# A change to a kernel

A Trainium2 kernel in raw Bass. Each change is traced through the code before it is run; then its result is given, and at the end why.

## The inputs

From the reference program:

~~~python
D_MODEL = 1024
BATCH = 1
SEQ = 256
DEPTH = 2
N_MIXERS = 4
EPS = 1e-6
Q_BLOCK = 128
CHUNK = 128
MLA_HEADS = 8
MLA_NOPE = 128
MLA_ROPE = 64
MLA_V = 128
MLA_Q_LORA = 384
MLA_KV_LORA = 256
ROPE_THETA = 10000.0
DIFF_HEADS = 8
DIFF_HD = D_MODEL // (2 * DIFF_HEADS)
MLSTM_HEADS = 8
MLSTM_QK = D_MODEL // 2 // MLSTM_HEADS
MLSTM_V = D_MODEL // MLSTM_HEADS
RET_HEADS = D_MODEL // 256
RET_QK = 256
RET_V = 2 * D_MODEL // RET_HEADS
FFN_HIDDEN = 2816
CONV_W = 3
DEPTH_2 = 1
HEAD_DIM = 64
MOBA_HEADS = 8
MOBA_BLOCK = 256
MOBA_TOPK = 3
DSA_HEADS = 8
DSA_MAX_TOPK = 256
IDX_HEADS = 8
IDX_DIM = 64
N_GROUPS = 4
EXPERTS_PER_GROUP = 8
N_EXPERTS = N_GROUPS * EXPERTS_PER_GROUP
EXPERT_TOPK = 2
EXPERT_FF = 512
DISPATCH_BLOCK = 256
Q_CHUNK = 128
RMS_EPS = 1e-6
NEG = -1e30
MOBA_WIDTH = MOBA_HEADS * HEAD_DIM
DSA_WIDTH = DSA_HEADS * HEAD_DIM
IDX_SCALE = (IDX_HEADS * IDX_DIM) ** -0.5
IN_COLS = sum(IN_SIZES)
SPLIT_POINTS = tuple(int(v) for v in np.cumsum(IN_SIZES)[:-1])
def setup_inputs(seed=0):
    out = dict(first_inputs(seed))
    for name, value in second_inputs(seed + 1).items():
        if name != "x":
            out[name + "_2"] = value
    return out
def setup_inputs(seed=0):
    import zlib
    import numpy as np
    out = dict(_drawn_inputs(seed))
    spreads = {}
    factors = {'ffn_conv_b': 3.262,
     'diff_subln_g': 3.859,
     'g_mix_2': 4.96,
     'g_ffn_2': 4.033,
     'b_group_2': 8.0,
     'b_expert_2': 8.0,
     'g_final_2': 2.836}
    for name, (base, spread) in spreads.items():
        noise = np.random.default_rng([zlib.crc32(name.encode()), seed]).standard_normal(out[name].shape)
        drawn = base * np.exp(spread * noise) if base else spread * noise
        out[name] = __import__('jax').numpy.asarray(drawn.astype(out[name].dtype))
    for name, factor in factors.items():
        out[name] = (out[name] * factor).astype(out[name].dtype)
    return out
~~~

## The kernel

This version passes the check below. Parts that the changes do not touch are left out, as marked.

~~~python
from contextlib import ExitStack
import numpy as np
import concourse.bass as bass
from concourse import mybir
F32 = mybir.dt.float32
F32R = mybir.dt.float32r
I32 = mybir.dt.int32
ALU = mybir.AluOpType
ACT = mybir.ActivationFunctionType
AX = mybir.AxisListType.X
P = 128
S = 256
NT = S // P
D = 1024
KT = D // P
# ... lines 16 to 21 left out
HD = 64
# ... lines 23 to 29 left out
NE, EF = 32, 512
NG, EPG = 4, 8
CAP = 64
ROUNDS = S // CAP
NP = NE // 2
PIECE = 2048
# ... lines 36 to 43 stand in the diff
C_COS = C_CAUS + NT * S
C_SIN = C_COS + NT * HD
C_END = C_SIN + NT * HD
def constants():
# ... lines 48 to 83 left out
    G, g = {}, 0
# ... lines 85 to 97 left out
        G[name] = g
        g += n
    G["diff_v"], G["ga"], G["pa"] = G["diff_att"] + 4, G["moba_att"] + 2, G["dsa_att"] + 2
    W, w = {}, 0
# ... lines 102 to 107 left out
        W[name] = w
        w += n
    return G, W
def build(nc, A, cst, out):
    G, W = plan()
    ctx = ExitStack()
    with ctx:
        def sb(name, shape, dt=F32):
            return ctx.enter_context(nc.sbuf_tensor(name, shape, dt))
        def sem(name):
            return ctx.enter_context(nc.semaphore(name))
        bank = [ctx.enter_context(nc.psum_tensor(f"bank{b}", [P, 512], F32)) for b in range(8)]
        with nc.sbuf_tensor("raw", [P, RING, PIECE], F32) as raw, \
# ... lines 121 to 127 stand in the diff
        convT = sb("convT", [P, 2, 4, 2, FT])
        gpre, gpost = sb("gpre", [P, D]), sb("gpost", [P, D])
        wr = sb("wr", [P, KT, NG + NE])
        br = sb("br", [P, NG + NE])
# ... lines 132 to 141 stand in the diff
            return room[:, at:at + n]
        def r3(ap, **k):
            return ap.rearrange("p (a b) -> p a b", **k)
        qT, kT = r3(view(0, 2048), b=S), r3(view(2048, 2048), b=S)
# ... lines 146 to 169 left out
        mtmp = r3(view(2048, 2048), b=512)
        fbuf = [[view((3 * b + x) * S, S) for x in range(3)] for b in range(4)]
        cpar = view(24 * S, 64).rearrange("p (a b c) -> p a b c", a=4, b=2)
        XgT = r3(view(0, KT * P), b=P)
# ... lines 174 to 187 stand in the diff
        w8 = rb[:, 0:8]
        r_top = [rb[:, 8 + 2 * n:10 + 2 * n] for n in range(5)]
        r_dif = [r3(rb[:, 24:32], b=NG), r3(rb[:, 32:48], b=EPG)]
        r_exp = [r3(rb[:, 48:56], b=NG), r3(rb[:, 56:72], b=EPG)]
# ... lines 192 to 194 left out
        bank_full = [sem(f"bank_full{b}") for b in range(8)]
        bank_moved = [sem(f"bank_moved{b}") for b in range(8)]
        arrived = [[sem(f"arrived{c}_{a}") for a in range(2)] for c in range(SLOTS)]
        halves_used = sem("halves_used")
        piece_here = [sem(f"piece_here{b}") for b in range(RING)]
        high_ready, low_ready, pieces_used = sem("high_ready"), sem("low_ready"), sem("pieces_used")
        x_high = sem("x_high")
        gpre_here, gpost_here = sem("gpre_here"), sem("gpost_here")
        s_const, s_tables, s_rows, s_x, s_gains, s_mla = (
            sem(n) for n in ("s_const", "s_tables", "s_rows", "s_x", "s_gains", "s_mla"))
        vec = sem("vec")
        h_ready, h_squares = sem("h_ready"), sem("h_squares")
        eps_set, sums_ready, guessed = sem("eps_set"), sem("sums_ready"), sem("guessed")
        xn_ready = sem("xn_ready")
        down_squares, down_ready = sem("down_squares"), sem("down_ready")
        roped = sem("roped")
        post_squares = sem("post_squares")
        neg_max, exped, probs = sem("neg_max"), sem("exped"), sem("probs")
        o_ready, scored, mixed_ready = sem("o_ready"), sem("scored"), sem("mixed_ready")
        lam_dots, lam_exps = sem("lam_dots"), sem("lam_exps")
        up_full, centre, conv_done = sem("up_full"), sem("centre"), sem("conv_done")
        conv_step, g_squared, g_inner, tanhed, g_half, hid_high, hid_ready = (
            sem(n) for n in ("conv_step", "g_squared", "g_inner", "tanhed", "g_half", "hid_high", "hid_ready"))
# ... lines 218 to 242 stand in the diff
        cos = r3(cs[:, C_COS:C_COS + NT * HD], b=HD)
        sin = r3(cs[:, C_SIN:C_SIN + NT * HD], b=HD)
        WIDTH = [PIECE] * W["end"]
        for name, widths in [("dq", [5 * QL, 3 * QL]), ("dkv", [6 * (KVL + MR), 2 * (KVL + MR)]),
# ... lines 247 to 250 left out
        HALVES = [(t, q) for q in range(2) for t in range(NT)]
        block = ctx.enter_context(nc.Block())
        @block.sync
        def _(sp):
            def load(p, moves, turn=0):
                if p >= RING:
                    sp.wait_ge(low_ready, p - RING + 1 + TURN * turn)
                for dst, src in moves:
                    sp.dma_start(dst, src).then_inc(piece_here[p % RING], 16)
# ... lines 260 to 276 left out
            for t in range(NT):
                sp.dma_start(h[:, t, :], A["x"][0, t * P:t * P + P, :]).then_inc(s_x, 16)
            sp.dma_start(cs[:, C_ID:C_ID + P], cst[:, C_ID:C_ID + P]).then_inc(s_const, 16)
# ... lines 280 to 284 left out
            sp.dma_start(cs[:, P:], cst[:, P:]).then_inc(s_tables, 16)
            sp.dma_start(gpost[:, 0:QL], A["mla_q_norm_g"][0].partition_broadcast(P)).then_inc(s_mla, 16)
            sp.dma_start(gpost[:, QL:QL + KVL], A["mla_kv_norm_g"][0].partition_broadcast(P)).then_inc(s_mla, 16)
# ... lines 288 to 294 left out
            weights(W["ukv"], A["mla_w_ukv"][0], [(0, 2, 1024 * n, 1024) for n in range(2)])
            pre_gains(1, A["norm_g"][0, 2])
            post_gains(0, A["norm_g"][0, 1])
            sp.dma_start(lamp[:, :, :].rearrange("p a b -> p (a b)"),
# ... lines 299 to 306 stand in the diff
                w = A["ffn_w_up"][l].rearrange("(k p) (a n) -> p k a n", p=P, a=2)
                d = raw[:, p % RING, :].rearrange("p (k a n) -> p k a n", a=2, n=P)
                load(p, [(d[:, :, a], w[:, :, a, bass.ds(j * P, P)]) for a in range(2)], turn)
            def ffn_down(p, l, m, turn=0):
# ... lines 311 to 352 left out
                    post_gains(4, A["g_final_2"])
            for x, at in [("a", 3656), ("b", 4680)]:
                for n in range(2):
                    weights(W["g" + x] + 2 * n, w_in[:, at + 512 * n:at + 512 * n + 512], two)
# ... lines 357 to 391 stand in the diff
                pool.wait_ge(high_ready, p + 1 + TURN * turn)
                pool.tensor_tensor(low[:, p % PARTS, 0:n], raw[:, p % RING, 0:n], high[:, p % PARTS, 0:n],
                                   ALU.subtract).then_inc(low_ready, 1)
            p = 0
# ... lines 396 to 407 left out
        def _(pe):
            owed = [0]
            def behind(ins):
                if owed[0]:
                    ins.then_inc(pieces_used, owed[0])
                owed[0] = 0
            def begin(g):
                if g >= 8:
                    moved(pe, g - 8)
                return bank[g % 8]
            def end(ins, g):
                ins.then_inc(bank_full[g % 8], 1)
            def product(out_, a, b, start, stop):
                first = pe.matmul(out_, a[0], b[0], start=start, stop=False)
# ... lines 422 to 433 left out
            def x_transposed(name, site):
                for q in range(2):
                    for t in range(NT):
                        pe.wait_ge(xn_ready, 4 * site + 2 * q + t + 1)
                        transposes(G[name] + 2 * q + t, [xn[:, t, P * k:P * k + P] for k in range(4 * q, 4 * q + 4)])
# ... lines 439 to 447 stand in the diff
                if k == 4:
                    while late:
                        moved(pe, late.pop(0))
            def by_token(g0, p0, x, k_counts, widths, order=None):
# ... lines 452 to 456 left out
                for n, ks in enumerate(k_counts):
                    p = p0 + n
                    pe.wait_ge(low_ready, p + 1)
                    w = parts(p, ks, sum(widths))
                    for ct in sorted(cols, key=lambda ct: group[ct]):
                        c, t = ct
                        at = sum(widths[:c])
                        for k in range(ks):
                            k_tile(k0 + k)
                            first, ins = product(bank[group[ct] % 8][:, 0:widths[c]],
# ... lines 467 to 474 left out
            def by_feature(g, ws, x, kt):
                b = begin(g)
                for n, w in enumerate(ws):
                    for k in range(kt):
                        k_tile(k)
                        first, ins = product(b[:, n * S:n * S + S], [y[:, k] for y in w], [y[:, k, :] for y in x],
# ... lines 481 to 594 left out
            def ffn(l):
                b = W[f"ffn{l}"]
                n0 = l * FT
                def up(p, j, turn=0):
                    pe.wait_ge(low_ready, p + 1 + TURN * turn)
                    w = [y[:, p % PARTS, :].rearrange("p (k a n) -> p k a n", a=2, n=P) for y in (high, low)]
                    for a in range(2):
                        for k in range(KT):
                            k_tile(k)
                            first, ins = product(bank[j % 4][:, a * S:a * S + S], [y[:, k, a, :] for y in w],
# ... lines 605 to 608 left out
                def down(p, j, n, turn=0, start=False, stop=False):
                    pe.wait_ge(low_ready, p + 1 + TURN * turn)
                    w = parts(p, 2, D)
                    for x in range(2):
                        pe.wait_ge(hid_ready, n + (n0 + 1 + x))
                        for t in range(NT):
                            for hf in range(2):
                                first, ins = product(bank[4 + 2 * t + hf][:, :],
# ... lines 617 to 700 left out
            def halves(ap):
# ... lines 702 to 717 left out
            for t in range(NT):
                pe.wait_ge(mixed_ready, t + 1)
                for q in range(2):
                    transposes(G["mix_t"] + 2 * t + q, [siga[:, t, P * k:P * k + P] for k in range(4 * q, 4 * q + 4)])
# ... lines 722 to 728 stand in the diff
            for t in range(NT):
                b = begin(G["router"] + t)
                for k in range(KT):
                    k_tile(k)
# ... lines 733 to 739 stand in the diff
            pe.matmul(b[:, NE:2 * NE], one, mask[:, 0, :], start=True, stop=False)
            pe.matmul(b[:, NE:2 * NE], tri, mask[:, 1, :], start=False, stop=True)
            pe.matmul(b[:, 2 * NE:3 * NE], one, mask[:, 0, :], start=True, stop=False)
            end(pe.matmul(b[:, 2 * NE:3 * NE], one, mask[:, 1, :], start=False, stop=True), G["pos"])
            moved(pe, G["pos"])
            def gather(n, first=0, last=KT, frees=0):
                if first == 0:
                    pe.wait_ge(sel_ready, 1 + n)
                for k in range(first, last):
                    for t in range(NT):
                        ins = pe.matmul(bank[2 + k // 4][:, P * (k % 4):P * (k % 4) + P],
                                        xn[:, t, P * k:P * k + P], Sel[:, t].rearrange("p e c -> p (e c)"),
# ... lines 752 to 793 stand in the diff
                    if k == 0 and last:
                        ins.then_inc(halves_used, 2)
# ... lines 796 to 839 stand in the diff
            def high_of(p, n=PIECE, turn=0):
                act.wait_ge(piece_here[p % RING], 32 * (p // RING + 1) + 32 * (TURN // RING) * turn)
                if p >= PARTS:
                    act.wait_ge(pieces_used, p - PARTS + 1 + TURN * turn)
                act.activation(high[:, p % PARTS, 0:n], raw[:, p % RING, 0:n], ACT.Copy).then_inc(high_ready, 1)
# ... lines 845 to 848 left out
            def squares(dst, src, junk, done):
                act.activation(junk, src, ACT.Square, accum_out=dst).then_inc(done, 1)
            def h_sums(site):
                for t in range(NT):
                    if site == 0:
                        act.wait_ge(s_x, 32)
                    else:
                        act.wait_ge(h_ready, 2 * (site - 1) + t + 1)
                    squares(st[:, t:t + 1], h[:, t, :], xn[:, t, :], h_squares)
                act.wait_ge(h_squares, 2 * site + 2)
                guess(st[:, 16:18], st[:, 0:2], D)
            def guess(dst, sums, width):
                act.activation(dst, sums, ACT.Abs_reciprocal_sqrt, bias=eps_t[:, 0:1],
                               scale=1.0 / width).then_inc(guessed, 1)
            loads = [0]
            def load_table(func):
                loads[0] += 1
                act.activation(eps_t[:, loads[0]:loads[0] + 1], eps_t[:, 0:1], func)
# ... lines 867 to 893 left out
            def attention(name, scale, biased, output, between=None):
                heads, maps, _ = STAGES[name]
                sc, tr, ou, _ = attention_groups(name, G[name])
                for s in range(heads + 3):
                    c = s % 2
                    if s < heads:
# ... lines 900 to 902 left out
                        for j in range(maps):
                            for t in range(NT):
                                src = sc_sb[:, c, j, t, :] if biased else bank[sc[s, 0] % 8][:, t * S:t * S + S]
# ... lines 906 to 1073 left out
            split(W["pb"] + 3)
            high_tiles("mix_t", TILE_HALVES, 4)
            split(W["end"])
            h_sums(5)
# ... lines 1078 to 1085 stand in the diff
            def pair(n):
                act.wait_ge(h1_full, 1 + n)
                act.activation(silu, bank[0][:, :], ACT.Silu).then_inc(silu_ready, 1)
                act.wait_ge(hidT_full, 1 + n)
# ... lines 1090 to 1104 stand in the diff
            def link(ins):
                steps[0] += 1
                ins.then_inc(vec, 1)
                dve.wait_ge(vec, steps[0])
            def refined(dst, src, width=D, n=2):
                v2, a = st[:, 32:32 + n], st[:, 48:48 + n]
                dve.tensor_scalar(v2, src, -0.5 / width, -0.5 * EPS, ALU.mult, ALU.add)
                guesses[0] += 1
                dve.wait_ge(guessed, guesses[0])
                link(dve.tensor_tensor(a, dst, dst, ALU.mult))
                link(dve.tensor_tensor(a, a, v2, ALU.mult))
                link(dve.scalar_tensor_tensor(dst, a, 1.5, dst, ALU.add, ALU.mult))
# ... lines 1117 to 1119 left out
            def blocks(ap, n):
                return ap[:, 0:n * P].rearrange("p (a b) -> p a b", b=P)
# ... lines 1122 to 1128 left out
                    ins = dve.scalar_tensor_tensor(low_, src, scale, high_, ALU.mult, ALU.subtract)
                ins.then_inc(bank_moved[g % 8], 1)
            def low_tiles(name, order, n, first=0, scale=None):
                for i, (t, q) in enumerate(order):
# ... lines 1133 to 1146 stand in the diff
            def post(site, banks, ring_groups):
                dve.wait_ge(gpost_here, 16 * (site + 1))
                for n, b in enumerate(banks):
                    t, hf = divmod(n, 2)
                    dve.wait_ge(post_squares, 4 * site + n + 1)
# ... lines 1152 to 1156 left out
                sums = st[:, 2:6].rearrange("p (t h) -> p t h", h=2)
                dve.tensor_tensor(st[:, 18:20], sums[:, :, 0], sums[:, :, 1], ALU.add).then_inc(sums_ready, 1)
                dve.wait_ge(sums_ready, site + 1)
# ... lines 1160 to 1162 left out
                for t in range(NT):
                    dve.scalar_tensor_tensor(h[:, t, :], xn[:, t, :], st[:, 16 + t:17 + t], h[:, t, :],
                                             ALU.mult, ALU.add).then_inc(h_ready, 1)
            rotations = {}
            def rope(g, t, nh, dst=None, done=roped, off=0):
                if rotations:
                    last = rotations["last"]
# ... lines 1170 to 1172 left out
                src = bank[g % 8][:, off:off + nh * HD].rearrange("p (h two d) -> p h two d", two=2, d=32)
# ... lines 1174 to 1189 left out
            def attention(name, scale, bias=None, output=None, between=None):
                heads, maps, _ = STAGES[name]
                sc, tr, ou, _ = attention_groups(name, G[name])
                for s in range(heads + 4):
                    if s < heads:
                        c = s % 2
                        for j in range(maps):
                            g = sc[s, j]
                            full(dve, g)
                            src = bank[g % 8][:, :].rearrange("p (t k) -> p t k", t=NT)
                            if bias:
# ... lines 1201 to 1204 left out
                                src = sc_sb[:, c, j]
# ... lines 1206 to 1383 left out
            for t in range(NT):
# ... lines 1385 to 1392 left out
                dve.tensor_tensor(siga[:, t, :], siga[:, t, :],
                                  mtmp[:, 2 * t:2 * t + 2, :].rearrange("p a b -> p (a b)"), ALU.add).then_inc(mixed_ready, 1)
            low_tiles("mix_t", TILE_HALVES, 4)
            for t in range(NT):
                for hf in range(2):
                    g = G["hyb_o"] + 2 * t + hf
                    full(dve, g)
                    x = h[:, t, 512 * hf:512 * hf + 512]
# ... lines 1401 to 1407 stand in the diff
                dve.tensor_copy(xT[:, 4:8, t * P:t * P + P], blocks(bank[g % 8], 4)).then_inc(bank_moved[g % 8], 1)
            link(dve.tensor_scalar(w8, cs[:, C_IOTA:C_IOTA + 8], -1.0, 8.0, ALU.mult, ALU.add))
            for t in range(NT):
                g = G["router"] + t
                full(dve, g)
                dve.tensor_tensor(lg[:, t, :], bank[g % 8][:, 0:NG + NE], br[:, :], ALU.add).then_inc(bank_moved[g % 8], 1)
# ... lines 1414 to 1422 left out
            minus_max(r_dif[0], lg[:, :, 0:NG], r_top[0], NG).then_inc(logits_max, 1)
# ... lines 1424 to 1457 left out
            link(dve.scalar_tensor_tensor(posm, bank[g % 8][:, 0:2 * NE].rearrange("p (t e) -> p t e", t=NT), 1.0, mask,
                                          ALU.add, ALU.mult))
            link(dve.tensor_scalar(posm, posm, -1.0, None, ALU.add))
            dve.tensor_reduce(st[:, 25:26], bank[g % 8][:, 2 * NE:3 * NE], AX, ALU.max).then_inc(bank_moved[g % 8], 1)
# ... lines 1462 to 1517 stand in the diff
        "b_expert_2", "w1_2", "w3_2", "w2_2", "g_final_2"]
def kernel(**inputs):
    import concourse.bacc as _bacc
# ... lines 1521 to 1533 left out
~~~

## The check

Each version is built for the chip and then run in the instruction-level simulator with its race detector on. The run must end, and the outputs must be finite and agree with the reference within bounds. A version can fail by a data race, a semaphore race, a deadlock, NaN or inf, wrong values, a read of memory that it has not written, or a refusal by the build. The simulator fills memory that was never written with NaN and refuses most reads of bytes that still belong to an earlier tile.

## Change 1, to the kernel above

~~~diff
--- before.py
+++ after.py
@@ -36,8 +36,9 @@
 RING = 4
 PARTS = 4
 TURN = 12
-SLOT = 4096
-SLOTS = 6
+HALF = 2048
+SLOTS = 8
+TURN_PAIRS = 4
 C_ID, C_TRI, C_ONE, C_IOTA = 0, 128, 256, 384
 C_DIST = 448
 C_CAUS = C_DIST + NT * S
@@ -121,7 +122,7 @@
                 nc.sbuf_tensor("high", [P, PARTS, PIECE], F32R) as high, \
                 nc.sbuf_tensor("low", [P, PARTS, PIECE], F32R) as low:
             pass
-        ring = sb("ring", [P, SLOTS, SLOT])
+        ring = sb("ring", [P, 3 * RING, HALF])
         cs = sb("cs", [P, C_END])
         prow = sb("prow", [P, 5, P])
         subT = sb("subT", [P, 1])
@@ -132,10 +133,12 @@
         lamp = sb("lamp", [P, 4, HD])
         h = sb("h", [P, NT, D])
         xn = sb("xn", [P, NT, D])
-        xh, xl = sb("xh", [P, KT, S], F32R), sb("xl", [P, KT, S], F32R)
+        with nc.sbuf_tensor("xh", [P, KT, S], F32R) as xh, nc.sbuf_tensor("xl", [P, KT, S], F32R) as xl:
+            pass
+        xspare = sb("xspare", [P, 2, HALF])
         hh, hl = sb("hh", [P, 4, S], F32R), sb("hl", [P, 4, S], F32R)
         st = sb("st", [P, 64])
-        eps_t = sb("eps_t", [P, 8])
+        eps_t = sb("eps_t", [P, 9])
         att = sb("att", [P, 4, 2, 2, 2])
         room = sb("room", [P, 11648])
         def view(at, n):
@@ -174,14 +177,15 @@
         hid = view(1024, EF)
         silu = view(1536, EF)
         hidT = r3(view(2048, EF), b=P)
-        ysb = view(2560, D)
-        Sel = view(3584, NT * 2 * CAP).rearrange("p (t e c) -> p t e c", t=NT, e=2)
-        SelG = view(3840, NT * 2 * CAP).rearrange("p (t e c) -> p t e c", t=NT, e=2)
-        SgT = r3(view(4096, NT * P), b=P)
-        gate, posm, mask = (r3(view(4352 + 64 * n, NT * NE), b=NE) for n in range(3))
-        lg = r3(view(4608, NT * 36), b=36)
-        rb = view(4700, 512)
-        xT = r3(view(8192, 2048), b=S)
+        Sel = view(2560, NT * 2 * CAP).rearrange("p (t e c) -> p t e c", t=NT, e=2)
+        selT = sb("selT", [P, 2, NT, P], F32R)
+        yh, yl = (y[:, :, :].rearrange("p a b -> p (a b)") for y in (hh, hl))
+        gate, posm, mask = (r3(view(10240 + 64 * n, NT * NE), b=NE) for n in range(3))
+        lg = r3(view(10432, NT * 36), b=36)
+        rb = view(10504, 512)
+        gpair = r3(view(11016, NT * 2), b=2)
+        gslot = view(11020, 1)
+        xT = r3(view(6144, 2048), b=S)
         flag = sb("flag", [P, 1], I32)
         wi, top8 = sb("wi", [P, NT, 8]), sb("top8", [P, NT, 8])
         ss_o, rs_o = sb("ss_o", [P, 16]), sb("rs_o", [P, 16])
@@ -218,25 +222,35 @@
         params_set, ffn_full = sem("params_set"), sem("ffn_full")
         logits_max, logits_exp, mask_ready, flag_ready = (
             sem(n) for n in ("logits_max", "logits_exp", "mask_ready", "flag_ready"))
-        sel_ready, selg_ready, xg_full, xg_ready, h1_full, h3_full, silu_ready, hidden_ready = (
-            sem(n) for n in ("sel_ready", "selg_ready", "xg_full", "xg_ready", "h1_full", "h3_full",
-                             "silu_ready", "hidden_ready"))
-        hidT_full, hidT_ready, sgT_full, sgT_ready, y_full, y_ready, pos_step, moe_full = (
-            sem(n) for n in ("hidT_full", "hidT_ready", "sgT_full", "sgT_ready", "y_full", "y_ready",
+        sel_ready, xg_full, xg_ready, h1_full, h3_full, silu_ready, hidden_ready = (
+            sem(n) for n in ("sel_ready", "xg_full", "xg_ready", "h1_full", "h3_full", "silu_ready", "hidden_ready"))
+        hidT_full, hidT_ready, selT_full, selT_ready, y_full, y_high, y_low, pos_step, moe_full = (
+            sem(n) for n in ("hidT_full", "hidT_ready", "selT_full", "selT_ready", "y_full", "y_high", "y_low",
                              "pos_step", "moe_full"))
-        zeros_ready = sem("zeros_ready")
-        out_ready, stored = sem("out_ready"), sem("stored")
+        rounds_done = sem("rounds_done")
+        last_added, last_squares, last_sums, gained = (
+            sem(n) for n in ("last_added", "last_squares", "last_sums", "gained"))
+        out_ready, stored = [sem(f"out_ready{t}") for t in range(NT)], sem("stored")
         def full(eng, g):
             eng.wait_ge(bank_full[g % 8], g // 8 + 1)
         def moved(eng, g):
             eng.wait_ge(bank_moved[g % 8], g // 8 + 1)
-        def slot(c, k, n):
-            return ring[:, c, 0:k * n].rearrange("p (k n) -> p k n", k=k)
+        tail = [(W["end"] - RING + x) % RING for x in range(RING)]
+        halves = [[view(8192, HALF), view(4096, HALF)]]
+        halves += [[ring[:, tail[2 * x + a]] for a in range(2)] for x in range(2)]
+        halves += [[ring[:, RING * (1 + a) + b] for a in range(2)] for b in tail]
+        halves += [[xspare[:, a] for a in range(2)]]
+        def slot_of(j, x, e):
+            return (6 * j + 2 * x + e) % SLOTS, (6 * j + 2 * x + e) // SLOTS
+        def rows_of(j, x, e, k, n):
+            a, k = divmod(k, HALF // n)
+            return halves[slot_of(j, x, e)[0]][a][:, n * k:n * k + n]
         def parts(p, k, n):
             return [x[:, p % PARTS, 0:k * n].rearrange("p (k n) -> p k n", k=k) for x in (high, low)]
-        def have(eng, c, a, turn):
+        def have(eng, j, x, a, four):
             for e in range(2):
-                eng.wait_ge(arrived[c + e][a], 16 * turn + 16)
+                c, turn = slot_of(j, x, e)
+                eng.wait_ge(arrived[c][a], 48 * four + (16 * turn + 16))
         ident = cs[:, C_ID:C_ID + P]
         caus = r3(cs[:, C_CAUS:C_CAUS + NT * S], b=S)
         dist = r3(cs[:, C_DIST:C_DIST + NT * S], b=S)
@@ -299,8 +313,8 @@
                          A["diff_lambda"][0].rearrange("a b -> (a b)").partition_broadcast(P)).then_inc(s_gains, 16)
             sp.dma_start(br[:, 0:NG], A["b_group_2"][0].partition_broadcast(P)).then_inc(s_gains, 16)
             sp.dma_start(br[:, NG:], A["b_expert_2"][0].partition_broadcast(P)).then_inc(s_gains, 16)
-            sp.dma_start(wr[:, :, 0:NG], A["w_group_2"][0].rearrange("(k p) n -> p k n", p=P)).then_inc(s_gains, 16)
-            sp.dma_start(wr[:, :, NG:], A["w_expert_2"][0].rearrange("(k p) n -> p k n", p=P)).then_inc(s_gains, 16)
+            sp.dma_start(wr[:, :, 0:NG], A["w_group_2"][0].rearrange("(p k) n -> p k n", p=P)).then_inc(s_gains, 16)
+            sp.dma_start(wr[:, :, NG:], A["w_expert_2"][0].rearrange("(p k) n -> p k n", p=P)).then_inc(s_gains, 16)
             def square(p, w):
                 weights(p, w, [(k, 2, 0, D) for k in range(0, w.shape[0] // P, 2)])
             def ffn_up(p, l, j, turn=0):
@@ -357,35 +371,42 @@
             for x in "ab":
                 square(W["p" + x], A[f"w_proj_{x}_2"][0])
             square(W["wout"], A["w_out_2"][0])
-            def pair(i, turn, first=False):
-                for x, (name, k, n) in enumerate([("w1_2", KT, EF), ("w3_2", KT, EF), ("w2_2", 4, D)]):
-                    w = A[name][0].rearrange("e (k p) n -> p e k n", p=P)
-                    for a in range(2):
-                        for e in range(2):
-                            c = 2 * x + e
-                            if not first:
-                                if e == 0:
-                                    sp.wait_ge(halves_used, 4 * x + 2 * a + 2 + (turn - 1) * 2 * SLOTS)
-                            elif c == 0 and a == 0:
-                                sp.wait_ge(low_ready, W["end"])
-                            elif c == 2 and a == 0:
-                                sp.wait_ge(pieces_used, W["end"])
-                            sp.dma_start(slot(c, k, n)[:, a * k // 2:(a + 1) * k // 2],
-                                         w[:, bass.ds(2 * i + e, 1), a * k // 2:(a + 1) * k // 2, :].rearrange(
-                                             "p e k n -> p (e k) n")).then_inc(arrived[c][a], 16)
-            pair(0, 0, first=True)
-            with sp.Fori(1, NP) as i:
-                pair(i, i)
+            def vacated(c, a):
+                if c == 0:
+                    sp.wait_ge(mixed_ready, 1)
+                elif c < 3:
+                    sp.wait_ge(low_ready, W["end"] - RING + 2 * (c - 1) + a + 1)
+                else:
+                    sp.wait_ge(pieces_used, W["end"] - RING + min(c - 3, RING - 1) + 1)
+            def four_pairs(i, four, begins=False):
+                for j in range(TURN_PAIRS):
+                    for x, name in enumerate(["w1_2", "w3_2", "w2_2"]):
+                        w = A[name][0].rearrange("e (p k) n -> p e (k n)", p=P)
+                        for a in range(2):
+                            for e in range(2):
+                                c, turn = slot_of(j, x, e)
+                                if begins and turn == 0:
+                                    vacated(c, a)
+                                elif e == 0:
+                                    sp.wait_ge(halves_used, 48 * four + (4 * (3 * j + x - SLOTS // 2) + 2 * a + 2))
+                                sp.dma_start(halves[c][a].unsqueeze(1),
+                                             w[:, bass.ds(8 * i + (2 * j + e), 1),
+                                               a * HALF:a * HALF + HALF]).then_inc(arrived[c][a], 16)
+            four_pairs(0, 0, begins=True)
+            with sp.Fori(1, NP // TURN_PAIRS) as i:
+                four_pairs(i, i)
             sp.wait_ge(flag_ready, 1)
             over = sp.value_load(flag[0:1, 0:1], min_val=0, max_val=1)
             with sp.If(over):
                 with sp.Fori(1, ROUNDS) as r:
-                    with sp.Fori(0, NP) as i:
-                        pair(i, r * NP + i)
-            for t in range(NT):
-                sp.wait_ge(out_ready, t + 1)
-                sp.dma_start(out[0, t * P:t * P + P, :], xn[:, t, :]).then_inc(stored, 16)
-            sp.wait_ge(stored, 16 * NT)
+                    with sp.Fori(0, NP // TURN_PAIRS) as i:
+                        four_pairs(i, r * (NP // TURN_PAIRS) + i)
+            for n in range(2):
+                for t in range(NT):
+                    sp.wait_ge(out_ready[t], n + 1)
+                    sp.dma_start(out[0, t * P:t * P + P, 512 * n:512 * n + 512],
+                                 xn[:, t, 512 * n:512 * n + 512]).then_inc(stored, 16)
+            sp.wait_ge(stored, 32 * NT)
         @block.gpsimd
         def _(pool):
             def lows(p, n=PIECE, turn=0):
@@ -439,9 +460,9 @@
                 for t in range(NT):
                     moved(pe, G[name] + t)
                 late.extend([G[name] + 2, G[name] + 3])
-            def keep_clock(n, b):
+            def keep_clock(n, b, x=xh):
                 for _ in range(n):
-                    pe.matmul(b[:, :], xh[:, 0, 0:P], xh[:, 0:2, :], start=True, stop=True)
+                    pe.matmul(b[:, :], x[:, 0, 0:P], x[:, 0:2, :], start=True, stop=True)
             WAIT = 32
             late = []
             def k_tile(k):
@@ -722,7 +743,7 @@
             for g in range(4):
                 moved(pe, G["mix_t"] + g)
             square_out("hyb_o", W["wout"], X)
-            keep_clock(12, begin(G["x5"]))
+            keep_clock(12, begin(G["x5"]), hl)
             x_transposed("x5", 5)
             pe.wait_ge(s_gains, 16 * 5)
             pe.wait_ge(s_tables, 16)
@@ -733,7 +754,7 @@
                     ins = pe.matmul(b[:, 0:NG + NE], xT[:, k, t * P:t * P + P], wr[:, k, :], start=k == 0, stop=k == KT - 1)
                 end(ins, G["router"] + t)
             b = begin(G["pos"])
-            keep_clock(24, b)
+            keep_clock(24, b, hl)
             pe.wait_ge(mask_ready, 1)
             tri, one = cs[:, C_TRI:C_TRI + P], cs[:, C_ONE:C_ONE + P]
             pe.matmul(b[:, 0:NE], tri, mask[:, 0, :], start=True, stop=True)
@@ -752,42 +773,51 @@
                                         start=t == 0, stop=t == NT - 1)
                         if k == 0 and t == 0 and frees:
                             ins.then_inc(halves_used, frees)
+                    if k == 3 and first == 0 and frees:
+                        pe.wait_ge(selT_ready, n)
                     if k % 4 == 3:
                         ins.then_inc(xg_full, 1)
-            def scatter(n, frees=0):
-                pe.wait_ge(sgT_ready, 1 + n)
-                pe.wait_ge(y_ready, 2 + 2 * n)
-                for t in range(NT):
-                    for hf in range(2):
-                        ins = pe.matmul(bank[4 + 2 * t + hf][:, :], SgT[:, t, :], ysb[:, 512 * hf:512 * hf + 512],
-                                        start=False, stop=False)
-                        if t == 0 and hf == 0 and frees:
+            def select_transposed(n, frees):
+                pe.wait_ge(xg_ready, 2 + 2 * n)
+                for e in range(2):
+                    for t in range(NT):
+                        ins = pe.matmul(bank[3][CAP * e:CAP * e + CAP, 0:2], Sel[:, t, e, :], gpair[:, t, :],
+                                        start=t == 0, stop=t == NT - 1)
+                        if e == 0 and t == 0:
                             ins.then_inc(halves_used, frees)
-            def pair(n, turn, first=False, opens=False, last=False):
+                for t in range(NT):
+                    ins = pe.transpose(bank[3][:, P * (1 + t):P * (2 + t)], Sel[:, t].rearrange("p e c -> p (e c)"), ident)
+                ins.then_inc(selT_full, 1)
+            def scatter(n, hf, odd, start=False, stop=False):
+                pe.wait_ge(y_high, 1 + hf + 2 * n)
+                pe.wait_ge(y_low, 1 + hf + 2 * n)
+                for t in range(NT):
+                    for x, y in enumerate((yh, yl)):
+                        ins = pe.matmul(bank[4 + 2 * t + hf][:, :], selT[:, odd, t, :], y[:, 512 * hf:512 * hf + 512],
+                                        start=start and x == 0, stop=stop and x == 1)
+                    if stop:
+                        ins.then_inc(moe_full, 1)
+            def pair(n, j, four, first=False, opens=False, last=False, start=False, stop=False):
                 pe.wait_ge(xg_ready, 1 + 2 * n)
-                if not first:
-                    pe.wait_ge(y_ready, 2 * n)
-                    pe.wait_ge(sgT_ready, n)
                 for x, done in enumerate((h1_full, h3_full)):
                     if x and not opens:
-                        scatter(n - 1, frees=2)
+                        for hf in range(2):
+                            scatter(n - 1, hf, (j - 1) % 2, start=start)
                     for k in range(KT):
                         if k == 4 and x == 0:
                             pe.wait_ge(xg_ready, 2 + 2 * n)
                         if k % 4 == 0:
-                            have(pe, 2 * x, k // 4, turn)
+                            have(pe, j, x, k // 4, four)
                         for e in range(2):
                             ins = pe.matmul(bank[x][CAP * e:CAP * e + CAP, :], XgT[:, k, CAP * e:CAP * e + CAP],
-                                            slot(2 * x + e, KT, EF)[:, k, :], start=k == 0, stop=k == KT - 1)
-                            if e == 0 and (k == 4 or k == 0 and (opens if x else not first)):
+                                            rows_of(j, x, e, k, EF), start=k == 0, stop=k == KT - 1)
+                            if k == 3 and e == 1 or k == 0 and e == 0 and x == 0 and not first:
                                 ins.then_inc(halves_used, 2)
                     ins.then_inc(done, 1)
+                    if x == 0:
+                        select_transposed(n, 2)
                 if not last:
                     gather(n + 1, 0, 6, frees=2)
-                if first:
-                    pe.wait_ge(zeros_ready, 1)
-                    for b in range(4, 8):
-                        pe.matmul(bank[b][:, :], hh[:, 0, 0:P], hh[:, 0:2, :], start=True, stop=False)
                 pe.wait_ge(hidden_ready, 1 + n)
                 for k in range(4):
                     ins = pe.transpose(bank[0][:, P * k:P * k + P], hid[:, P * k:P * k + P], ident)
@@ -796,44 +826,41 @@
                 ins.then_inc(hidT_full, 1)
                 if not last:
                     gather(n + 1, 6, KT)
+                    pe.wait_ge(xg_ready, 3 + 2 * n)
                 pe.wait_ge(hidT_ready, 1 + n)
-                have(pe, 4, 0, turn)
-                have(pe, 4, 1, turn)
-                for hf in range(2):
-                    if hf == 1:
-                        pe.wait_ge(selg_ready, 1 + n)
-                        for t in range(NT):
-                            ins = pe.transpose(bank[0][:, P * t:P * t + P],
-                                               SelG[:, t].rearrange("p e c -> p (e c)"), ident)
-                        ins.then_inc(sgT_full, 1)
-                        if not last:
-                            pe.wait_ge(xg_ready, 4 + 2 * n)
-                    for k in range(4):
+                for k in range(4):
+                    if k % 2 == 0:
+                        have(pe, j, 2, k // 2, four)
+                    for hf in range(2):
                         for e in range(2):
                             ins = pe.matmul(bank[1 + hf][CAP * e:CAP * e + CAP, :], hidT[:, k, CAP * e:CAP * e + CAP],
-                                            slot(4 + e, 4, D)[:, k, 512 * hf:512 * hf + 512],
+                                            rows_of(j, 2, e, k, D)[:, 512 * hf:512 * hf + 512],
                                             start=k == 0, stop=k == 3)
-                            if hf == 1 and k == 2 and e == 0:
-                                ins.then_inc(halves_used, 2)
-                    ins.then_inc(y_full, 1)
-            gather(0)
-            pair(0, 0, first=True, opens=True)
-            with pe.Fori(1, NP - 1) as i:
-                pair(i, i)
-            pair(NP - 1, NP - 1, last=True)
-            scatter(NP - 1)
+                        if k == 3:
+                            ins.then_inc(y_full, 1)
+                    if k == 1:
+                        ins.then_inc(halves_used, 2)
+                if last:
+                    for hf in range(2):
+                        scatter(n, hf, j % 2, stop=stop)
+            def one_round(base, fours, first=False):
+                gather(base)
+                for j in range(TURN_PAIRS):
+                    pair(base + j, j, fours, first=first and j == 0, opens=j == 0, start=first and j == 1)
+                with pe.Fori(1, NP // TURN_PAIRS - 1) as i:
+                    for j in range(TURN_PAIRS):
+                        pair(base + TURN_PAIRS * i + j, j, fours + i)
+                for j in range(TURN_PAIRS):
+                    i = NP // TURN_PAIRS - 1
+                    pair(base + (TURN_PAIRS * i + j), j, fours + i, last=j == TURN_PAIRS - 1, stop=first)
             pe.wait_ge(flag_ready, 1)
             over = pe.value_load(flag[0:1, 0:1], min_val=0, max_val=1)
+            one_round(0, 0, first=True)
             with pe.If(over):
                 with pe.Fori(1, ROUNDS) as r:
-                    gather(r * NP)
-                    pair(r * NP, r * NP, opens=True)
-                    with pe.Fori(1, NP - 1) as i:
-                        pair(r * NP + i, r * NP + i)
-                    pair(r * NP + (NP - 1), r * NP + (NP - 1), last=True)
-                    scatter(r * NP + (NP - 1))
-            for b in range(4, 8):
-                pe.matmul(bank[b][:, :], hh[:, 0, 0:P], hh[:, 0:2, :], start=False, stop=True).then_inc(moe_full, 1)
+                    one_round(r * NP, r * (NP // TURN_PAIRS))
+                pe.matmul(bank[3][:, 0:2], Sel[:, 0].rearrange("p e c -> p (e c)"), gpair[:, 0, :], start=True,
+                          stop=True).then_inc(rounds_done, 1)
         @block.scalar
         def _(act):
             ready = [0]
@@ -1078,8 +1105,6 @@
             for t in range(NT):
                 tiles(G["x5"] + t, xT, t, 4)
             load_table(ACT.Exp)
-            act.activation(hh[:, 0:2, :], cs[:, 0:2 * S].rearrange("p (a b) -> p a b", b=S), ACT.Copy,
-                           scale=0.0).then_inc(zeros_ready, 1)
             for n in range(2):
                 act.wait_ge(logits_max, n + 1)
                 act.activation(r_exp[n], r_dif[n], ACT.Exp).then_inc(logits_exp, 1)
@@ -1090,15 +1115,25 @@
                 act.activation(hidT.rearrange("p a b -> p (a b)"), bank[0][:, :], ACT.Copy).then_inc(hidT_ready, 1)
                 for hf in range(2):
                     act.wait_ge(y_full, 2 * n + (1 + hf))
-                    act.activation(ysb[:, 512 * hf:512 * hf + 512], bank[1 + hf][:, :], ACT.Copy).then_inc(y_ready, 1)
+                    act.activation(yh[:, 512 * hf:512 * hf + 512], bank[1 + hf][:, :], ACT.Copy).then_inc(y_high, 1)
+            act.wait_ge(flag_ready, 1)
+            over = act.value_load(flag[0:1, 0:1], min_val=0, max_val=1)
             with act.Fori(0, NP) as i:
                 pair(i)
-            act.wait_ge(flag_ready, 1)
-            over = act.value_load(flag[0:1, 0:1], min_val=0, max_val=1)
             with act.If(over):
                 with act.Fori(NP, ROUNDS * NP) as n:
                     pair(n)
-            h_sums(6)
+            load_table(ACT.Abs_reciprocal_sqrt)
+            for n, (t, hf) in enumerate(HALVES):
+                act.wait_ge(last_added, n + 1)
+                squares(st[:, 2 + 2 * t + hf:3 + 2 * t + hf], h[:, t, 512 * hf:512 * hf + 512],
+                        view(512 * n, 512), last_squares)
+            act.wait_ge(last_sums, 1)
+            guess(st[:, 16:18], st[:, 18:20], D)
+            act.wait_ge(gained, 5)
+            for hf in range(2):
+                x = xn[:, 1, 512 * hf:512 * hf + 512]
+                act.activation(x, x, ACT.Copy, scale=st[:, 17:18]).then_inc(out_ready[1], 1)
         @block.vector
         def _(dve):
             steps = [0]
@@ -1133,14 +1168,18 @@
                     g = G[name] + i
                     x = [y[:, first + n * q:first + n * q + n, t * P:t * P + P] for y in (xl, xh)]
                     low_part(g, x[0], x[1], blocks(bank[g % 8], n), scale)
-            def normed(site):
+            def normed(site, by_rows=False):
                 dve.wait_ge(h_squares, 2 * site + 2)
                 refined(st[:, 16:18], st[:, 0:2])
                 dve.wait_ge(gpre_here, 16 * (site + 1))
                 for t, q in HALVES:
                     x = slice(512 * q, 512 * q + 512)
-                    dve.scalar_tensor_tensor(xn[:, t, x], h[:, t, x], st[:, 16 + t:17 + t], gpre[:, x],
-                                             ALU.mult, ALU.mult).then_inc(xn_ready, 1)
+                    if by_rows:
+                        dst = blocks(xn[:, t, x], 4)
+                        src, g = (y.rearrange("p (d k) -> p k d", k=KT)[:, 4 * q:4 * q + 4, :] for y in (h[:, t, :], gpre[:, :]))
+                    else:
+                        dst, src, g = xn[:, t, x], h[:, t, x], gpre[:, x]
+                    dve.scalar_tensor_tensor(dst, src, st[:, 16 + t:17 + t], g, ALU.mult, ALU.mult).then_inc(xn_ready, 1)
             def x_transposed(name, site):
                 normed(site)
                 low_tiles(name, HALVES, 4)
@@ -1401,7 +1440,7 @@
                     dve.tensor_tensor(x, x, bank[g % 8][:, :], ALU.add).then_inc(bank_moved[g % 8], 1)
                 moved(dve, G["hyb_o"] + 2 * t + 1)
                 dve.tensor_copy(st[:, 24:25], h[:, t, 0:1]).then_inc(h_ready, 1)
-            normed(5)
+            normed(5, by_rows=True)
             for t in range(NT):
                 g = G["x5"] + NT + t
                 full(dve, g)
@@ -1462,56 +1501,70 @@
             moved(dve, g)
             dve.tensor_scalar(flag[:, :], st[:, 25:26], CAP + 0.5, None, ALU.is_gt).then_inc(flag_ready, 1)
             iota = cs[:, C_IOTA:C_IOTA + CAP].unsqueeze(1).to_broadcast([P, 2, CAP])
-            def of_pair(ap, t, i):
-                return ap[:, t, bass.ds(2 * i, 2)].unsqueeze(2).to_broadcast([P, 2, CAP])
             def select(n, i):
-                for t in range(NT):
-                    ins = dve.tensor_tensor(Sel[:, t], iota, of_pair(posm, t, i), ALU.is_equal)
+                dve.tensor_copy(gpair, gate[:, :, bass.ds(2 * i, 2)])
+                for t in range(NT):
+                    ins = dve.tensor_tensor(Sel[:, t], iota, posm[:, t, bass.ds(2 * i, 2)].unsqueeze(2).to_broadcast(
+                        [P, 2, CAP]), ALU.is_equal)
                 ins.then_inc(sel_ready, 1)
             def take(n):
                 for q in range(2):
                     dve.wait_ge(xg_full, 1 + q + 2 * n)
                     dve.tensor_copy(XgT[:, 4 * q:4 * q + 4, :], blocks(bank[2 + q], 4)).then_inc(xg_ready, 1)
-            def pair(n, i, last=False):
-                dve.wait_ge(sel_ready, 1 + n)
-                for t in range(NT):
-                    ins = dve.tensor_tensor(SelG[:, t], Sel[:, t], of_pair(gate, t, i), ALU.mult)
-                ins.then_inc(selg_ready, 1)
+            def pair(n, i, odd, last=False):
+                dve.wait_ge(selT_full, 1 + n)
+                for e in range(2):
+                    dve.tensor_copy(gslot[CAP * e:CAP * e + CAP], bank[3][CAP * e:CAP * e + CAP, e:e + 1])
+                dve.tensor_copy(selT[:, odd].rearrange("p a b -> p (a b)"), bank[3][:, P:3 * P]).then_inc(selT_ready, 1)
                 if not last:
-                    dve.wait_ge(selg_ready, 1 + n)
                     select(n + 1, i + 1)
                 dve.wait_ge(h3_full, 1 + n)
                 dve.wait_ge(silu_ready, 1 + n)
-                dve.tensor_tensor(hid, silu, bank[1][:, :], ALU.mult).then_inc(hidden_ready, 1)
+                dve.wait_ge(selT_ready, 1 + n)
+                dve.scalar_tensor_tensor(hid.rearrange("p (k d) -> p d k", k=4), silu.rearrange("p (d k) -> p d k", k=4),
+                                         gslot, bank[1][:, :].rearrange("p (d k) -> p d k", k=4), ALU.mult,
+                                         ALU.mult).then_inc(hidden_ready, 1)
                 if not last:
                     take(n + 1)
-                dve.wait_ge(sgT_full, 1 + n)
-                dve.tensor_copy(SgT.rearrange("p a b -> p (a b)"), bank[0][:, 0:NT * P]).then_inc(sgT_ready, 1)
+                for hf in range(2):
+                    dve.wait_ge(y_high, 1 + hf + 2 * n)
+                    dve.tensor_tensor(yl[:, 512 * hf:512 * hf + 512], bank[1 + hf][:, :],
+                                      yh[:, 512 * hf:512 * hf + 512], ALU.subtract).then_inc(y_low, 1)
             def one_round(base):
                 select(base, 0)
                 take(base)
-                with dve.Fori(0, NP - 1) as i:
-                    pair(base + i, i)
-                pair(base + (NP - 1), NP - 1, last=True)
+                with dve.Fori(0, NP // 2 - 1) as i:
+                    for odd in range(2):
+                        pair(base + 2 * i + odd, 2 * i + odd, odd)
+                pair(base + (NP - 2), NP - 2, 0)
+                pair(base + (NP - 1), NP - 1, 1, last=True)
+            over = dve.value_load(flag[0:1, 0:1], min_val=0, max_val=1)
             one_round(0)
-            over = dve.value_load(flag[0:1, 0:1], min_val=0, max_val=1)
             with dve.If(over):
                 with dve.Fori(1, ROUNDS) as r:
                     dve.tensor_scalar(posm, posm, -float(CAP), None, ALU.add).then_inc(pos_step, 1)
                     dve.wait_ge(pos_step, r)
                     one_round(r * NP)
-            for t in range(NT):
-                for hf in range(2):
-                    dve.wait_ge(moe_full, 2 * t + hf + 1)
-                    x = h[:, t, 512 * hf:512 * hf + 512]
-                    ins = dve.tensor_tensor(x, x, bank[4 + 2 * t + hf][:, :], ALU.add)
-                ins.then_inc(h_ready, 1)
-            dve.wait_ge(h_squares, 14)
-            refined(st[:, 16:18], st[:, 0:2])
+                dve.wait_ge(rounds_done, 1)
+            for n, (t, hf) in enumerate(HALVES):
+                dve.wait_ge(moe_full, n + 1)
+                x = h[:, t, 512 * hf:512 * hf + 512]
+                dve.tensor_tensor(x, x, bank[4 + 2 * t + hf][:, :], ALU.add).then_inc(last_added, 1)
             dve.wait_ge(gpost_here, 5 * 16)
-            for t in range(NT):
-                dve.scalar_tensor_tensor(xn[:, t, :], h[:, t, :], st[:, 16 + t:17 + t], gpost[:, :],
-                                         ALU.mult, ALU.mult).then_inc(out_ready, 1)
+            dve.wait_ge(last_added, 4)
+            for n, (t, hf) in enumerate(HALVES):
+                dve.tensor_tensor(xn[:, t, 512 * hf:512 * hf + 512], h[:, t, 512 * hf:512 * hf + 512],
+                                  gpost[:, 512 * hf:512 * hf + 512], ALU.mult).then_inc(gained, 1)
+            sums = st[:, 2:6].rearrange("p (t h) -> p t h", h=2)
+            dve.wait_ge(last_squares, 4)
+            dve.tensor_tensor(st[:, 18:20], sums[:, :, 0], sums[:, :, 1], ALU.add).then_inc(last_sums, 1)
+            dve.wait_ge(last_sums, 1)
+            refined(st[:, 16:18], st[:, 18:20])
+            dve.wait_ge(gained, 4)
+            dve.tensor_copy(st[:, 26:27], st[:, 17:18]).then_inc(gained, 1)
+            for hf in range(2):
+                x = xn[:, 0, 512 * hf:512 * hf + 512]
+                dve.tensor_scalar(x, x, st[:, 16:17], None, ALU.mult).then_inc(out_ready[0], 1)
 _INS = ["x", "norm_g", "ffn_w_up", "ffn_conv_w", "ffn_conv_b", "ffn_w_down", "mla_w_dq", "mla_q_norm_g", "mla_w_uq",
         "mla_w_dkv", "mla_kv_norm_g", "mla_w_ukv", "mla_w_o", "diff_w_qkv", "diff_lambda", "diff_subln_g", "diff_w_o",
         "g_mix_2", "w_in_2", "w_proj_a_2", "w_proj_b_2", "w_out_2", "g_ffn_2", "w_group_2", "b_group_2", "w_expert_2",
~~~

### Trace

1. Hunks in order.
 - Constants: HALF=2048, SLOTS=8, TURN_PAIRS=4.
 - Tensors: `ring` becomes 12×2048, `xh`/`xl` are released under `xspare`, `eps_t` 9. `room` views move, `selT` is new, `yh`/`yl` lie on `hh`/`hl`.
 - Semaphores: `selT_*`, `y_high`/`y_low`, `rounds_done` and the `last_*` set. `zeros_ready` and `selg_ready` go.
 - Sync: router and expert weights use "(p k)"; `vacated` and `four_pairs`; the output is stored in halves.
 - Tensor: `keep_clock` on `hl`; new gather, `select_transposed`, scatter, pair and `one_round`.
 - Scalar: `yh`, last squares, half of the final scaling.
 - Vector: `normed(by_rows)`, gate per slot, `yl`, new ending.

2. Space. `ring` was 6·4096·4 = 98304 B and is 12·2048·4 = 98304 B, equal to raw+high+low. `xspare` is 16384 B over `xh`+`xl` at 8192 each. Growth is `selT` 2048 B plus 4 B. Printed tensors: 98304 ring, 6912 cs, 2560 prow, 4 subT, 1408 convT, 8192 gains, 1296 wr and br, 1024 lamp, 16384 h and xn, 16384 xspare, 8192 hh/hl, 420 st/eps/att, 46592 room, 2048 selT, 260 small ones: 209980. The Trainium skill gives about 208 KiB usable on its SBUF page, 212992 B. It fits, though lines 192-194 are left out.

3. Room views. XgT 0-1024, hid to 1536, silu to 2048, hidT to 2560, Sel to 2816, half slots 4096-6144 and 8192-10240, xT 6144-8192, gate/posm/mask 10240-10432, lg to 10504, rb to 11016, gpair to 11020, gslot 11020. Nothing overlaps within 11648.

4. Do the weight rows match? Router row is 8p+k. `by_rows` puts h[8d+k] at xn[128k+d], so after the transpose partition d, tile k holds 8d+k. w1/w3 flatten to (k n)=4096; `rows_of` with n=512 gives four k per half. w2 row is 4p+k with two k per half, and `hid` is written so that hid[128k+d]=silu[4d+k]. All agree. Python name check: the tensor block's `def halves(ap)` is local, while `rows_of` closes over the outer list.

5. First fill. Indices 0-7 use slots 0-7 at turn 0. Slot 1 half 0 waits `low_ready` end-3, which is piece end-4, in raw tail[0]. Slot 2 half 1 waits end. Slots 3-6 wait `pieces_used` end-3..end for high/low of tail[0..3]. Slot 7 waits end, after the last product reads `xh`; the later `keep_clock` calls read `hl`. Slot 0 waits `mixed_ready` 1 over room 4096-6144 and 8192-10240. Does siga or another t=1 operand live there? mtmp is at 2048-4096; the place of siga and lines 1385-1392 are left out, so no fault can be read off.

6. `halves_used`. Pair 0: h1 k=3 gives 2, select_transposed 4, h3 k=3 gives 6, gather(1) 8, down k=1 gives 10; pair 1's first matmul gives 12. Step 4 (j=1,x=1) waits 4·0+2=2 and 4, correct for step 0. At four=1, j=0, x=0 the wait is 48-16+2=34, step 8 half 0. In the last pair, no gather occurs, but the first hid transpose carries the 2. A later round's first pair has first=False and adds the last 2. Each slot is used three times per four pairs, so 48·four+16·turn+16 matches. The count at k=3 is on e=1, after both experts have read; the TensorE page states that matmuls complete in order.

7. PSUM banks. Bank 3: `select_transposed` waits `xg_ready` 2+2n, so the take has read it. The next gather waits `selT_ready` n+1 after k=3, before k=4 writes bank 3. Bank 2: gather(n+1) follows scatter(n-1), which waits both y_high and y_low at 2n. Down writes bank 2 only after `xg_ready` 3+2n. Bank 1: h3 follows the same scatter; down follows `hidden_ready`. Bank 0: h1 of the next pair follows `hidT_ready`. Scalar reads bank 1 or 2 before Vector does, through `y_high`. No collision.

8. Does the opening pair without scatter lose a wait? Pair 0 gathers pair 1 into bank 2, whose previous content was taken (`xg_ready` 2 waited). For a later round the final scatter of pair 15 waited both y counts. Closed.

9. Accumulation. Round 0 pair 1 calls scatter(0) with start=True; x==0 restricts it to the first matmul of each of banks 4-7. Others add. The last scatter sets stop in round 0 and increments `moe_full` in order (t0,h0),(t1,h0),(t0,h1),(t1,h1), equal to HALVES. On the chip, on overflow later rounds add with start False, bits remain set, and Vector waits `rounds_done` before reading; that increment is on a last, in-order matmul.

10. selT parity. Pair n writes `selT[:, odd]`; scatter(n-2), the last reader, precedes select_transposed(n) on TensorE. Scatter(n-1) reads the other half; `selT_ready` n was waited in gather(n). For the last pair `hidden_ready` follows Vector's wait on `selT_ready`. In the loop j=0 uses (-1)%2=1, the parity of pair 3.

11. Sel, gpair, gslot. Select(n+1) overwrites Sel and gpair after `selT_full` n+1; gather(n) precedes it. gslot is written from bank 3 column e for expert e, then the wait on the later copy covers it before the scalar read. The gate now multiplies hid instead of SelG, linear in the output. The gate itself is older than the linked posm chain.

12. yh/yl. Scalar overwrites yh after `y_full` of n, behind scatter(n-1) on TensorE; Vector writes yl after `y_high`. Both are F32R with a high and a low part, as is selT, holding 0 and 1. `hl` read by keep_clock was written by earlier stages, in left-out lines. hidden has one PSUM input, legal.

13. Deadlock? Vector selT(n) needs TensorE select(n), which needs take(n), issued earlier. Take(n+1) second half needs gather 6-7, which TensorE issues before its `xg_ready` 3+2n wait; 3+2n is the first half. It clears.

14. Ending. Squares junk uses room 0-2048 after `last_added`, when experts are finished. `guess` follows `last_sums`; refined increments its guess count once as before. `gained` reaches 4, then the fifth comes after refined and releases Scalar's t=1 scaling. Each `out_ready[t]` has one incrementing engine; stored reaches 64 = 32·NT. eps_t column 8 exists for the added table load.

15. No fault follows from the printed lines. The riskiest new access is the early DMA into slot 0 of `room`, ordered by `mixed_ready` 1, with the layout there partly unseen. Next is bank 3, closed by `pe.wait_ge(selT_ready, n)`. The forecast is a pass.

Verdict before the run: it passes the check (chance of passing: 77 in 100).

### Result

The version failed with a data race.

~~~text
RaceCondition: Single-core race (core 0)
READ(flag) without proper synchronization with prior op WRITE(flag) which is DVE instruction #979, but this READ is only synchronized with DVE instructions through #978.
Prior Instruction I-12177 : DVE TensorScalarPtr wait:S[bank_moved1]>=31 out=[dt.int32@flag_set:[[1, 128], [1, 1]]] in=[dt.float32@st_set+25:[[64, 128], [1, 1]], 64.5] op0=AluOpType.is_gt reverse0=False op1=AluOpType.bypass reverse1=False apply_transpose=False is_tensor_scalar_addr=False is_scalar_tensor_tensor=False is_tensor_tensor_scan=False negate_second_output=False  update:S[flag_ready]++1
Current Instruction I-12179 : DVE TensorLoad out=[R[DVE_tmp_load_flag_12178]] in=[dt.int32@flag_set:[[1, 1], [1, 1]]] 
~~~

## Trying a fix

No step of the trace found this. The message says that DVE's `TensorLoad`, I-12179, reads `flag` while it is synchronized with DVE only through #978; #979, the `is_gt` write of `flag`, is not covered. That write carries `flag_ready`, but DVE never waits for it. Before the change `over = dve.value_load(...)` stood after `one_round(0)`, whose waits, such as `dve.wait_ge(sel_ready, 1 + n)`, covered later DVE instructions and so #979. The change moved the load before `one_round(0)`, where only the definition of functions lies between write and load. A repair here is to make DVE wait for `flag_ready` 1 directly before the load. Sync, Tensor and Scalar already have that wait before theirs. Keeping the early load preserves the intended order.

~~~diff
--- before.py
+++ after.py
@@ -1539,4 +1539,5 @@
                 pair(base + (NP - 2), NP - 2, 0)
                 pair(base + (NP - 1), NP - 1, 1, last=True)
+            dve.wait_ge(flag_ready, 1)
             over = dve.value_load(flag[0:1, 0:1], min_val=0, max_val=1)
             one_round(0)
~~~

`flag_ready` is incremented once, by the write itself, so reaching 1 proves that #979 is complete before the load. DVE has already issued that write and its own wait on the `pos` bank is earlier, so no deadlock arises and no count or space changes. The risk left is a second fault in the expert rounds or the ending that this early stop hid; the printed waits there appear to close. Chance of passing: 82 in 100.

The patched version passed the check.

The pass confirms that the wait on `flag_ready` was the missing order, and that no other fault stopped this run; the patched version was not run on a chip. It cures the fault, giving up no overlap beyond waiting for the flag write. The first try says that only function definitions lie between write and load, but `iota = cs[:, C_IOTA:C_IOTA + CAP]...` stands there too; it issues no instruction.

## Why change 1 failed

The rule that decides the case is that program order on Vector does not make a read after a write safe. The message and the Trainium skill's VectorE page both bear it out. The page measured stale values between two Vector instructions, not for a register load, so harm on a chip is possible: a stale flag could send Vector down another branch than the other engines.

The trace in hindsight. The fault is in a place that no step visited. Step 1 lists Vector's hunk as "gate per slot, `yl`, new ending" and omits that `over = dve.value_load(...)` crosses `one_round(0)`. Step 13 looks at Vector's rounds for deadlock and step 14 goes on to the ending, so the load's new neighbours were never compared.

Step 11 used the right rule for `gslot`, where it looked for a semaphore wait between a Vector write and a Vector read, but it was not applied to `flag`. Comparing the four printed loads of the flag would have shown that Vector's alone had no wait for `flag_ready` before it.

Step 15 is false where it says that no fault follows from the printed lines, since the unguarded load is printed. It also ranked the slot 0 DMA as riskiest, which the result does not bear out, and the patched version passed with that DMA unchanged. The byte total of step 2 and the `halves_used` counts of step 6 recount correctly.

To carry over. When a change moves a register load or other read on the engine that wrote the value, check which semaphore wait now stands between that write and the read, since the old position may have relied on waits inside the code it was moved across.
